# A change to a kernel

A Trainium2 kernel in raw Bass. Each change is traced through the code before it is run; then its result is given, and at the end why.

## The inputs

From the reference program:

~~~python
D_MODEL = 1024
BATCH = 1
SEQ = 256
DEPTH = 2
GRID_W = 64
CTX_LEN = 256
N_EVEN = (DEPTH + 1) // 2
N_ODD = DEPTH // 2
H_A = 4
DK_A = 128
DV_A = 128
H_B = 4
DK_B = 64
DV_B = 128
CONV_W = 3
CHUNK = 32
MIX_W = H_A * DV_A + H_B * DV_B
N_HEADS_C = 8
N_KV_C = 2
GROUP_C = N_HEADS_C // N_KV_C
HEAD_DIM = 128
AXIS_DIM = HEAD_DIM // 2
Q_BLOCK = 128
ROPE_THETA = 10000.0
D_QKV_C = (N_HEADS_C + 2 * N_KV_C) * HEAD_DIM
D_FF = ((8 * D_MODEL // 3 + 255) // 256) * 256
AB_SPLIT = (H_A * DK_A, H_A * DV_A, H_A * DV_A, H_A * DK_A, H_A * DK_A,
            2 * H_B * DK_B, H_B * DV_B, H_B * DV_B, 4 * H_B)
D_AB_IN = sum(AB_SPLIT)
CHUNK_2 = 64
N_MIXERS = 2
N_CONV_LAYERS = (DEPTH + 1) // 2
N_GDN_LAYERS = DEPTH // 2
CONV_WIDTH = 3
GDN_HEADS = 8
GDN_HEAD_DIM = D_MODEL // GDN_HEADS
GDN_QK_DIM = GDN_HEADS * GDN_HEAD_DIM
GDN_V_DIM = GDN_HEADS * GDN_HEAD_DIM
GDN_CONV_WIDTH = 4
GDN_IN_DIM = 2 * GDN_QK_DIM + 2 * GDN_V_DIM + 2 * GDN_HEADS
N_GROUPS = 8
TOP_K = 2
def setup_inputs(seed=0):
    out = dict(first_inputs(seed))
    for name, value in second_inputs(seed + 1).items():
        if name != "x":
            out[name + "_2"] = value
    return out
def setup_inputs(seed=0):
    import zlib
    import numpy as np
    out = dict(_drawn_inputs(seed))
    spreads = {}
    factors = {'hgrn_lb': 3.114,
     'ab_out_g': 4.707,
     'attn_qk_g': 8.0,
     'gdn_norm_w_2': 32.196,
     'moe_group_b_2': 4.625,
     'moe_expert_b_2': 13.532}
    for name, (base, spread) in spreads.items():
        noise = np.random.default_rng([zlib.crc32(name.encode()), seed]).standard_normal(out[name].shape)
        drawn = base * np.exp(spread * noise) if base else spread * noise
        out[name] = __import__('jax').numpy.asarray(drawn.astype(out[name].dtype))
    for name, factor in factors.items():
        out[name] = (out[name] * factor).astype(out[name].dtype)
    return out
~~~

## The kernel

This version passes the check below. Parts that the changes do not touch are left out, as marked.

~~~python
from contextlib import ExitStack
import numpy as np
import concourse.bass as bass
from concourse import mybir
F32 = mybir.dt.float32
ALU = mybir.AluOpType
ACT = mybir.ActivationFunctionType
AX_X = mybir.AxisListType.X
P = 128
D = 1024
KC = D // P
SEQ = 256
# ... lines 13 to 61 left out
class Counts:
    def __init__(self):
# ... lines 64 to 67 left out
        self.normed = 0
# ... lines 69 to 80 left out
def build(nc, I, out):
    ctx = ExitStack()
    with ctx:
        def sb(name, shape):
            return ctx.enter_context(nc.sbuf_tensor(name, shape, F32))
        made = {}
        def sem(name):
            if name not in made:
                made[name] = ctx.enter_context(nc.semaphore(name))
            return made[name]
        ps = ctx.enter_context(nc.psum_tensor("ps", [P, 8, 512], F32))
        y_bank = ps[:, 0:4, :]
        ring = sb("ring", [P, SLOTS, UNIT])
        x_sb = sb("x_sb", [P, 4, D])
        hT = sb("hT", [P, KC, NT])
        h = sb("h", [P, 2, D])
        v_scale = sb("v_scale", [P, D])
        v_shift = sb("v_shift", [P, D])
        v_gate = sb("v_gate", [P, D])
        v_tmp = sb("v_tmp", [P, D])
        junk = sb("junk", [P, D])
# ... lines 102 to 105 left out
        rounds_i = ctx.enter_context(nc.sbuf_tensor("rounds_i", [P, 1], mybir.dt.int32))
        eps_t = sb("eps_t", [P, 1])
        zero_t = sb("zero_t", [P, 512])
        note = sb("note", [1, 1])
        rs = sb("rs", [P, 2])
        ys = sb("ys", [P, 3])
        stat = sb("stat", [P, 6, 8])
# ... lines 113 to 135 left out
        gate = A(4, D)
        o = A(4, D)
# ... lines 138 to 141 left out
        hg_q = [hg_q0[:, 0, :], hg_q0[:, 1, :], halves(v_scale)[:, 0, :], halves(v_scale)[:, 1, :]]
        hg_z = [[hg_z0[:, hh, d, :] for d in range(2)] for hh in range(2)]
        hg_z += [[halves(v)[:, d, :] for d in range(2)] for v in (v_shift, v_tmp)]
# ... lines 145 to 155 left out
        lat_scale, lat_shift = (v.rearrange("p a b -> p (a b)") for v in (T1, T2))
# ... lines 157 to 189 left out
        z_slots = x_sb[:, 0, :]
# ... lines 191 to 218 left out
        g_z = A(2, D)
# ... lines 220 to 224 left out
        g_norm = A(P)
        lv = A(LEVELS, P)
        g_o0, g_o1 = gkb[:, 0], gkb[:, 1]
        quarter = lambda v: v.rearrange("p (a b) -> p a b", a=4)
        two = lambda v: [quarter(v[:, 0:512]), quarter(v[:, 512:1024])]
        LT, AT, DD, DT_, TT, LM = ([None] * 4 for _ in range(6))
        LT[0], AT[0] = A(4, P), A(4, P)
        LT[1], AT[1] = A(4, P), A(4, P)
        LM[1], LM[2], AT[2] = A(4, P), A(4, P), A(4, P)
        DT_[3], TT[3] = A(4, P), A(4, P)
        (DD[0], DT_[0]), (TT[0], LM[0]) = two(h[:, 0, :]), two(h[:, 1, :])
        (DD[1], DT_[1]), TT[1] = two(junk[:, :]), two(v_tmp[:, :])[1]
        (LT[2], DD[2]), (DT_[2], TT[2]) = two(v_scale[:, :]), two(v_shift[:, :])
        (AT[3], LM[3]), (LT[3], DD[3]) = two(x_sb[:, 0, :]), two(x_sb[:, 1, :])
        g_squares = [x_sb[:, 1, :], v_scale[:, :]]
        LM_TURNED = [1, 2, 9, 10]
        def d_ready(lvl, s):
            return (5, 8, 13, 16)[s] if lvl == 1 else 16 + 8 * (lvl - 2) + (3, 4, 7, 8)[s]
        def t_done(lvl, s):
            return (3, 4, 7, 8)[s] if lvl == 1 else 8 * (lvl - 1) + s + 1
        def turned_read(lvl, s):
            return s + 1 if lvl == 1 else 8 * (lvl - 2) + 8 + s + 1
        def step_done(lvl, s):
            return 4 * (lvl - 1) + s + 1
        mod_dram = nc.dram_tensor("mod_dram", [6, 6 * D], F32).ap()
        slot_filled = [sem(f"slot_filled_{s}") for s in range(2 * SLOTS + 1)]
        block_done, gu_evacuated = sem("block_done"), sem("gu_evacuated")
        tp_full, tp_evacuated = sem("tp_full"), sem("tp_evacuated")
        h_ready, x_updated = sem("h_ready"), sem("x_updated")
        constants_loaded, x_loaded = sem("constants_loaded"), sem("x_loaded")
        class Teller:
            def __init__(self, engine):
                self.engine, self.told = engine, {}
            def __call__(self, ins, s):
                self.told[s.name] = self.told.get(s.name, 0) + 1
                ins.then_inc(s, 1)
                self.engine.wait_ge(s, self.told[s.name])
        def slot(s):
            if s == SPARE_SLOT:
                return ring_more[:, 0, :]
            return ring[:, s, :] if s < SLOTS else ring_more[:, s - SLOTS + 1, :]
        def slot_pair(g, u):
            if g == SPARE_SLOT:
                return ring_more[:, 0:3:2, :]
            return ring[:, g:u + 1, :] if g < SLOTS else ring_more[:, g - SLOTS + 1:u - SLOTS + 2, :]
        def slot_two(s):
            return ring[:, s:s + 2, :].rearrange("p s n -> p (s n)").rearrange("p (k n) -> p k n", k=KC)
        SPARE_SLOT = 2 * SLOTS
        OUT_AT = 2
        UP_SLOT = [7, 9, 11, 1]
        GATE_SLOT = [[6, 8, 10, 0], [SPARE_SLOT, 8, 10, 0]]
        DOWN_SLOT = [2, 3, 4, 5]
        ROW = {"l0": 0, "l0c": 1, "l1": 2, "l1c": 3, "b0": 4, "b1": 5}
        PRE = [("l0c", 1, I["norm_g"][0, 2]), ("l0", 1, I["norm_g"][0, 2]),
               ("l1c", 0, I["norm_g"][1, 0]), ("l1", 0, I["norm_g"][1, 0]), ("l1", 1, I["norm_g"][1, 2]),
               ("b0", 0, I["norm_w_2"][0, 0]), ("b0", 1, I["norm_w_2"][0, 2]),
               ("b1", 0, I["norm_w_2"][1, 0]), ("b1", 1, I["norm_w_2"][1, 2])]
        POST = [("l0c", 0, I["norm_g"][0, 1]), ("l0", 0, I["norm_g"][0, 1]),
                ("l0c", 1, I["norm_g"][0, 3]), ("l0", 1, I["norm_g"][0, 3]),
                ("l1", 0, I["norm_g"][1, 1]), ("l1", 1, I["norm_g"][1, 3]),
# ... lines 285 to 290 left out
        GROUPS_PER_LAYER = 6 * D // GROUP
        ADA_B = (2, 2, 2, 2, 2, 1, 1, 1)
        FIRST_GROUPS = 4
        ADA_BEFORE_B = FIRST_GROUPS + 7 + 24
# ... lines 295 to 304 left out
        for i, blocks in enumerate(STEP_BLOCKS):
            g = FIRST_GROUPS + 7 + 3 * i
            early = 3 if i == 7 else 2
            FILLS += [blocks[0], ("ada", g), *blocks[1:early], ("ada", g + 1), ("ada", g + 2), *blocks[early:]]
        FILL_BANK = {f: 4 + (i + 1) % 2 if i < FILLS_BEFORE_SCAN else 5 + i % 2 for i, f in enumerate(FILLS)}
        assert FILLS_BEFORE_SCAN % 2 == 1
        RING_BLOCKS = [f for f in FILLS if f[0] not in ("ada", "rows")]
        BLOCK_NO = {f: 1 + i for i, f in enumerate(RING_BLOCKS)}
# ... lines 313 to 316 left out
        def pairs_by_release():
            reads = [("ada", g) for g in range(FIRST_GROUPS)] + [f for f in FILLS if f[0] != "rows"]
            reads = [weights_of(f) for f in reads + [("ada", g) for g in range(ADA_BEFORE_B, N_ADA)]]
            last = {w: i for i, w in enumerate(reads)}
# ... lines 321 to 329 left out
        FIRST_BANK = (0, 1, 6, 7)
        def spread_view(v, r):
            return ps[:, SPREAD_BANK[v][r]:SPREAD_BANK[v][r] + 2, :].rearrange("p a b -> p (a b)")
# ... lines 333 to 340 left out
        def ada_stores_through(g):
            return sum(ada_group_of(i)[3] for i in range(FIRST_GROUPS, g + 1))
        def row_all(ap1d):
            return ap1d.rearrange("(o n) -> o n", o=1).broadcast_to([P, ap1d.shape[0]])
        block = ctx.enter_context(nc.Block())
        @block.sync
        def _(sp):
# ... lines 348 to 351 left out
            def sp_loop(count):
                if count > 0:
                    with sp.Fori(0, count) as r:
# ... lines 355 to 359 left out
            def fill(s, src, free=None):
                free = free_at[s] if free is None else free
                if ada_free[s] > 0:
                    sp.wait_ge(sem("ada_group_done"), ada_free[s])
                    ada_free[s] = 0
                elif not isinstance(free, int) or free > 0:
                    sp.wait_ge(block_done, free)
# ... lines 367 to 369 left out
                sp.dma_start(dst, src).then_inc(slot_filled[s], 16)
# ... lines 371 to 378 left out
            def fill_two(s, src):
                for each in (s, s + 1):
                    if ada_free[each] > 0:
                        sp.wait_ge(sem("ada_group_done"), ada_free[each])
                        ada_free[each] = 0
                    elif free_at[each] > 0:
                        sp.wait_ge(block_done, free_at[each])
                sp.dma_start(slot_two(s), src.rearrange("(p k) n -> p k n", k=KC)).then_inc(slot_filled[s], 16)
            def ada_groups(count):
                for _ in range(count):
                    name, j, _, _, _, col = ada_group_of(ada_next[0])
                    ada_next[0] += 1
                    s = n.two_slots(PAIRS)
                    fill_two(s, I[name][j][:, col:col + GROUP])
                    ada_free[s] = ada_free[s + 1] = ada_next[0]
# ... lines 394 to 398 left out
            def stream_units(srcs, lasts):
                s = n.two_slots(PAIRS)
                for u, (src, last) in enumerate(zip(srcs, lasts)):
# ... lines 402 to 406 left out
            def mlp(count, units_of):
# ... lines 408 to 421 left out
                for k, (g, u, d) in enumerate(rest):
# ... lines 423 to 437 left out
            def gate_up_load(s, src):
                sp.dma_start(slot(s).rearrange("p (k n) -> p k n", k=KC),
# ... lines 440 to 444 left out
            def first_experts_ahead():
                sp.wait_ge(x_updated, 10)
                experts_ahead(0)
            def experts(l):
# ... lines 449 to 455 left out
                def down_load(s, src):
                    sp.dma_start(slot(s), src.rearrange("(p j) n -> p (j n)", j=2)).then_inc(slot_filled[s], 16)
                sp.wait_ge(block_done, b0 + 2)
                gate_up_load(GATE_SLOT[0][3], I["moe_w_gate_2"][l, 3])
                gate_up_load(UP_SLOT[3], I["moe_w_up_2"][l, 3])
                sp.wait_ge(block_done, b0 + 4)
                down_load(DOWN_SLOT[1], I["moe_w_down_2"][l, 1])
                down_load(DOWN_SLOT[2], I["moe_w_down_2"][l, 2])
                sp.wait_ge(block_done, b0 + 5)
                down_load(DOWN_SLOT[0], I["moe_w_down_2"][l, 0])
                sp.wait_ge(block_done, b0 + 6)
                down_load(DOWN_SLOT[3], I["moe_w_down_2"][l, 3])
                def quad(expert, parity, done):
                    gate_up_load(GATE_SLOT[parity][0], expert("moe_w_gate_2", 0))
                    sp.wait_ge(used_gate_up, done)
                    gate_up_load(UP_SLOT[0], expert("moe_w_up_2", 0))
                    for a in range(1, QUAD):
                        gate_up_load(GATE_SLOT[parity][a], expert("moe_w_gate_2", a))
                        gate_up_load(UP_SLOT[a], expert("moe_w_up_2", a))
                    sp.wait_ge(used_down, done)
                    for a in range(QUAD):
                        down_load(DOWN_SLOT[a], expert("moe_w_down_2", a))
                with sp.Fori(0, QUADS // 2 - 1) as r:
                    for j in range(2):
                        quad(lambda name, a: I[name][l, bass.ds(r * (2 * QUAD) + ((1 + j) * QUAD + a), 1)].rearrange("o a b -> (o a) b"),
                             1 - j, r * 2 + (1 + j + QUADS * l))
                quad(lambda name, a: I[name][l, (QUADS - 1) * QUAD + a], 1, QUADS - 1 + QUADS * l)
                n.block += 1
                n.pos = 0
# ... lines 485 to 491 stand in the diff
            stream_two(w[:, 512:1024], ("v", 3))
            ada_groups(1)
            ada_groups(1)
            stream_units([unit(0), unit(1536)], [("hg", 1), ("hg", 3)])
            ada_groups(1)
            ada_groups(1)
            stream_units([unit(2048)], [("hg", 5)])
            ada_groups(1)
            stream_two(w[:, 1024:1536], ("gate", 3))
            ada_groups(1)
            ada_groups(1)
            stream_units([unit(EH), unit(1536 + EH)], [("hg", 7), ("hg", 9)])
            ada_groups(4)
            ada_groups(2)
            stream_units([unit(2048 + EH)], [("hg", 11)])
            ada_groups(1)
            ada_groups(5)
            stream_two(w[:, 2560:3072], ("qk", 3))
            ada_groups(3)
            ada_groups(1)
            stream_two(w[:, 3072:3584], ("ml_v", 3))
            ada_groups(3)
            ada_groups(2)
            stream_two(w[:, 3584:4096], ("ml_gate", 3))
            ada_groups(1)
            ada_groups(2)
            ada_groups(sum(ADA_B))
# ... lines 519 to 546 left out
            sp.wait_ge(sem("arena_passed_on"), 1)
# ... lines 548 to 550 left out
            for t in range(2):
                sp.wait_ge(x_updated, n.x - 1 + t)
                sp.dma_start(out[0, t * P:(t + 1) * P, :], x_sb[:, 2 + t, :]).then_inc(sem("result_stored"), 16)
            sp.wait_ge(sem("result_stored"), 32)
        @block.gpsimd
        def _(pool):
# ... lines 557 to 562 left out
            def load(dst, src, s):
                loads[s.name] = loads.get(s.name, 0) + 16
                pool.dma_start(dst, src).then_inc(s, 16)
            def arrived(s):
                pool.wait_ge(s, loads[s.name])
            def pre():
# ... lines 569 to 572 left out
                load(v_scale[:, :], row_all(row[(3 * half + 1) * D:(3 * half + 2) * D]), sem("vectors_loaded"))
                load(v_shift[:, :], row_all(row[3 * half * D:(3 * half + 1) * D]), sem("vectors_loaded"))
                load(v_tmp[:, :], row_all(g), sem("vectors_loaded"))
                arrived(sem("vectors_loaded"))
                tell(nc.gpsimd.tensor_scalar(v_scale[:, :], v_scale[:, :], 1.0, None, ALU.add), vec_step)
                tell(nc.gpsimd.tensor_tensor(v_scale[:, :], v_scale[:, :], v_tmp[:, :], ALU.mult), sem("pre_ready"))
            def post():
                which, half, g = POST[made_post[0]]
                if made_post[0] > 0:
                    pool.wait_ge(x_updated, n.x)
                made_post[0] += 1
                row = mod_dram[ROW[which]]
                load(v_gate[:, :], row_all(row[(3 * half + 2) * D:(3 * half + 3) * D]), sem("vectors_loaded"))
                load(v_tmp[:, :], row_all(g), sem("vectors_loaded"))
                arrived(sem("vectors_loaded"))
                tell(nc.gpsimd.tensor_tensor(v_gate[:, :], v_gate[:, :], v_tmp[:, :], ALU.mult), sem("post_ready"))
            for i, c in enumerate((I["c"][0], I["c_ctx"], I["c_2"][0])):
                load(cond[:, i, :], c.rearrange("(p k) -> p k", k=KC), sem("cond_loaded"))
            for dst, src in ((ident, "ident"), (s_le_t, "s_le_t"), (s_ge_t, "s_ge_t")):
                load(dst[:, :], I[src], constants_loaded)
            def group_bias(g):
                name, j, _, m_, _, col = ada_group_of(g)
                b = I[name.replace("_w", "_b")][j]
                src = b[col:col + GROUP].rearrange("(u n) -> u n", u=STRIPS)
                for r in range(m_):
                    load(group_rows[r:r + 97:32, g % 4, :], src, sem(f"ada_bias_loaded_{g % 4}"))
            def group_store(g):
                _, _, _, m_, row, col = ada_group_of(g)
                pool.wait_ge(sem("ada_rows_ready"), g + 1)
                for r in range(m_):
                    pool.dma_start(mod_dram[row + r, col:col + GROUP].rearrange("(u n) -> u n", u=STRIPS),
                                   group_rows[r:r + 97:32, g % 4, :]).then_inc(sem("mod_stored"), 16)
                pool.wait_ge(sem("mod_stored"), 16 * ada_stores_through(g))
                if g + 4 < N_ADA:
                    group_bias(g + 4)
# ... lines 608 to 615 stand in the diff
                group_bias(g + 4)
            tell(nc.gpsimd.memset(w_gates, 0.0), vec_step)
            tell(nc.gpsimd.memset(gate_bias, 0.0), vec_step)
            s = sem("ab_constants")
            load(chunk_masks, I["chunk_masks"], s)
            load(chunk_starts, I["chunk_starts"], s)
            for d in range(2):
                for part in range(2):
                    at = 4 * (2 * d + part)
                    load(w_gates[:, :, part, 32 * d:32 * d + 4],
                         I["ab_w_in"][0][:, 4096 + at:4100 + at].rearrange("(p k) n -> p k n", k=KC), s)
                    load(gate_bias[32 * d:32 * d + 4, part:part + 1],
                         I["ab_gate_b"][0, 2 * d + part].rearrange("(n o) -> n o", o=1), s)
            load(lbs[:, 0:3], I["hgrn_lb"], s)
            load(w_conv, I["ab_conv"], s)
            n.h += 4
            pool.wait_ge(h_ready, n.h)
            for g in range(4, ADA_BEFORE_B):
                if g == 8:
                    post()
                group_store(g)
            pool.wait_ge(sem("ml_rows"), 1)
            load(out_g, row_all(I["ab_out_g"][0]), sem("out_g_loaded"))
            for g in range(ADA_BEFORE_B, N_ADA):
                group_store(g)
            n.h += 4
            pre()
# ... lines 643 to 655 left out
            load(rope, I["rope"], sem("att_constants"))
            for i in range(2):
                load(qk_g[:, i, :], row_all(I["attn_qk_g"][0, i]), sem("att_constants"))
# ... lines 659 to 665 left out
            def router_weights(l):
                s = sem("route_w_loaded")
                load(w_route[:, :, 0:N_GROUPS], I["moe_group_w_2"][l].rearrange("(p k) n -> p k n", k=KC), s)
                load(w_route[:, :, N_GROUPS:ROUTE_W - 1], I["moe_expert_w_2"][l].rearrange("(p k) n -> p k n", k=KC), s)
                load(w_sg, I["shared_gate_w_2"][l].rearrange("(p k) n -> p (k n)", k=KC), s)
                load(route_b[:, 0:N_GROUPS], row_all(I["moe_group_b_2"][l]), s)
                load(route_b[:, N_GROUPS:ROUTE_W - 1], row_all(I["moe_expert_b_2"][l]), s)
# ... lines 673 to 675 left out
            def slot_constants():
                pool.wait_ge(x_updated, n.x)
                load(slot_index, I["slot_index"], sem("slot_constants_loaded"))
                load(round_limits, I["round_limits"], sem("slot_constants_loaded"))
            pre()
            pool.wait_ge(x_updated, n.x)
            load(w_sconv, I["conv_w_2"], sem("sconv_w_loaded"))
# ... lines 683 to 694 left out
            load(w_gconv, I["gdn_conv_w_2"], s)
            load(w_gdn_ba[:, :, :], I["gdn_in_w_2"][0][:, 4096:4112].rearrange("(p k) n -> p k n", k=KC), s)
            load(gdn_vec[:, 0, :], row_all(I["gdn_a_log_2"][0]), s)
            load(gdn_vec[:, 1, :], row_all(I["gdn_dt_bias_2"][0]), s)
            load(g_norm, row_all(I["gdn_norm_w_2"][0]), s)
            load(lv, I["levels"], s)
# ... lines 701 to 712 left out
        def _(pe):
# ... lines 714 to 725 left out
            def products(outs, lhsT_of, slots, start=True, stop=True):
# ... lines 727 to 732 left out
                else:
                    for u, s in enumerate(slots):
# ... lines 735 to 754 left out
            def transposes(srcs, parts=P):
# ... lines 756 to 759 left out
                for j, src in enumerate(srcs):
# ... lines 761 to 770 left out
            def norm_tiles(tiles, between=None):
                for i, _ in enumerate(tiles):
# ... lines 773 to 777 left out
            def mixer_out(tiles, col0, begun=None):
# ... lines 779 to 784 left out
                for i, t in enumerate(tiles):
# ... lines 786 to 792 left out
            def mlp(total, col0, last=True, lead=False):
# ... lines 794 to 811 left out
                def down(i_par, tp_wait, fill_wait, first=False):
# ... lines 813 to 817 left out
                    for t in range(2):
                        for half in range(2):
                            for j in range(2):
                                m = pe.matmul(ps[:, 2 * t + half, :], hidT[:, i_par, j, t * P:(t + 1) * P],
                                              ring[:, s, j * D + half * 512:j * D + (half + 1) * 512],
# ... lines 823 to 859 left out
            def ada_groups(count, bank):
                for _ in range(count):
                    g = ada_next[0]
                    _, _, lo, m_, _, _ = ada_group_of(g)
                    ada_next[0] += 1
                    s = n.two_slots(PAIRS)
                    filled(s)
                    part = slice(STRIP * (g % 2), STRIP * (g % 2) + STRIP)
                    for k in range(KC):
                        for u in range(STRIPS):
                            m = pe.matmul(ps[32 * u:32 * u + m_, bank, part], cond[:, lo:lo + m_, k],
                                          slot_two(s)[:, k, STRIP * u:STRIP * (u + 1)],
                                          start=k == 0, stop=k == KC - 1, skip_group_check=True)
                    m.then_inc(sem("ada_group_done"), 1)
# ... lines 874 to 885 left out
                return ps[:, fill_bank(f, gu_evacuated, n.gu), :]
            def unit_block(f, s, c):
                if c == 0:
                    filled(s)
                outs = ring_bank(f)
                for k in range(KC):
                    m = pe.matmul(outs, ring[:, s, k * EH + c * P:k * EH + (c + 1) * P], hT[:, k, :], start=k == 0, stop=k == KC - 1)
                m.then_inc(block_done, 1)
            def chunk_block(f, s, c):
                if c == 0:
                    filled(s)
                outs = ring_bank(f)
                for k in range(KC):
                    m = pe.matmul(outs, slot_two(s)[:, k, c * P:(c + 1) * P], hT[:, k, :], start=k == 0, stop=k == KC - 1)
                m.then_inc(block_done, 1)
            def token_block(f, s, t):
                if t == 0:
                    filled(s)
                outs = ring_bank(f)
                for k in range(KC):
                    m = pe.matmul(outs, hT[:, k, t * P:(t + 1) * P], slot_two(s)[:, k, :], start=k == 0, stop=k == KC - 1)
                m.then_inc(block_done, 1)
            def conditioning():
                g = ada_next[0]
                ada_groups(1, fill_bank(("ada", g), sem("ada_rows_ready"), g + 1))
            def gate_rows(part):
                bank = fill_bank(("rows", part), sem("ml_gates_read"), part + 1)
# ... lines 913 to 924 stand in the diff
                    for u in range(STRIPS):
                        one = ident[:, 32 * u + r:32 * u + r + 1].broadcast_to([P, P])
                        m = pe.matmul(ps[:, SPREAD_BANK[v][r] + half, STRIP * u:STRIP * (u + 1)], one, group_rows[:, g, :],
                                      start=True, stop=True)
                m.then_inc(sem("vectors_spread"), 1)
            s = n.two_slots(PAIRS)
            for t in range(4):
                b = n.h % 2
                n.h += 1
                pe.wait_ge(h_ready, n.h)
                if t >= 2:
                    pe.wait_ge(tp_evacuated, n.tp)
                else:
                    pe.wait_ge(sem("spread_read"), 2)
                for half in range(2):
                    transposes([h[:, b, 4 * half + kk::KC] for kk in range(4)])
                pe.wait_ge(tp_evacuated, n.tp)
                token_block(("v", t), s, t)
                if t % 2 == 1:
                    conditioning()
            s = n.two_slots(PAIRS)
            for j in range(6):
                if j == 4:
                    s = n.two_slots(PAIRS)
                unit_block(("hg", j), s + (j == 2 or j == 3), j % 2)
                if j % 2 == 1:
                    conditioning()
# ... lines 952 to 1044 left out
            for hd in range(MLSTM_HEADS):
# ... lines 1046 to 1053 left out
                for d in range(2):
# ... lines 1055 to 1061 left out
                    ada_groups(ADA_B[i], 5 - d)
# ... lines 1063 to 1215 left out
            def shared_down(i, tp0):
# ... lines 1217 to 1219 left out
                for t in range(2):
                    for half in range(2):
                        for j in range(2):
                            m = pe.matmul(ps[:, 2 * t + half, :], hidT[:, i, j, t * P:(t + 1) * P],
                                          ring[:, s, j * D + half * 512:j * D + (half + 1) * 512],
                                          start=False, stop=False, skip_group_check=True)
                m.then_inc(block_done, 1)
            def moe(l):
# ... lines 1228 to 1264 left out
                def one_round(c, parity, landed, last=False):
# ... lines 1266 to 1295 left out
                    for half in range(2):
                        for j in range(2):
                            for a in range(QUAD):
                                m = pe.matmul(ps[a * CAP:(a + 1) * CAP, 4 + half, :], q_hidT[:, j, a * CAP:(a + 1) * CAP],
                                              slot(DOWN_SLOT[a])[:, j * D + half * 512:j * D + (half + 1) * 512],
# ... lines 1301 to 1474 left out
        def _(act):
# ... lines 1476 to 1486 left out
            def root_of_norm():
                n.normed += 1
                act.wait_ge(sem("mean_square"), n.normed)
                tell(nc.scalar.activation(rs[:, 0:1], rs[:, 0:1], ACT.Sqrt), sem("rms_ready"))
# ... lines 1491 to 1501 left out
            def update_tiles(tiles, block_of):
                nc.scalar.preload_act_table(ACT.Sqrt)
                for i, t in enumerate(tiles):
                    update_tile(i, block_of(i))
            def update_tile(i, complete):
# ... lines 1507 to 1510 left out
                tell(nc.scalar.activation(junk[:, :], yt, ACT.Square, scale=float(D) ** -0.5,
                                          accum_out=ys[:, 0:1]), sem("act_step"))
                tell(nc.scalar.activation(ys[:, 1:2], ys[:, 0:1], ACT.Sqrt, bias=eps_t[:, :]), sem("y_rms_ready"))
# ... lines 1514 to 1517 left out
            def update_and_norm(blocks):
                nc.scalar.preload_act_table(ACT.Sqrt)
                for i, t in enumerate(LAT):
# ... lines 1521 to 1530 left out
            def mlp(total, last=True, ahead=None, updated=True):
# ... lines 1532 to 1543 left out
                for r in act_loop(pairs):
                    for j in range(2):
                        sigmoid(0, r * 6 + (b0 + 3 * (j + 1)))
                        turn(j, r * 2 + (tp0 + j + 1))
                        sigmoid(1, r * 6 + (b0 + 3 * (j + 1) + 1))
                for i in range(2 * pairs, total):
                    if i + 1 < total:
                        sigmoid(0, b0 + 3 * (i + 1))
                    if ahead is not None:
                        nc.scalar.preload_act_table(ACT.Sqrt)
                        root_of_norm()
                    turn(i % 2, tp0 + i + 1)
                    if i + 1 < total:
                        sigmoid(1, b0 + 3 * (i + 1) + 1)
                tell.told["sig_ready"] = told + 2 * total
                tell.told["tp_evacuated"] = tp0 + total
                n.block += 3 * total
                n.tp += total
                n.gu += 2 * total
                b1 = n.block
                if ahead is not None:
                    root_of_norm()
                    for i, t in enumerate(ahead if updated else ()):
                        n.h += 1
                        turned(t)
                        update_tile(i, b1)
                elif last:
# ... lines 1571 to 1582 stand in the diff
                    evacuate(hT[:, 4 * half:4 * half + 4, t * P:(t + 1) * P])
            def block(f):
                act.wait_ge(block_done, BLOCK_NO[f])
                act.wait_ge(gu_evacuated, BLOCK_NO[f] - 1)
                return fill_view(f)
            def sigmoids(i):
                hd, d = divmod(i, 2)
                if i >= 2:
                    act.wait_ge(sem("hg_out"), i - 1)
                tell(nc.scalar.activation(T1[:, d, :], hg_z[hd][d], ACT.Sigmoid), sem("act_step"))
                tell(nc.scalar.activation(hg_z[hd][d], hg_z[hd][d], ACT.Sigmoid, scale=-1.0), sem("hg_sig"))
            def decays(i):
                d = i % 2
                nc.scalar.preload_act_table_set("natural_log_exp_and_others")
                act.wait_ge(sem("hg_f"), i + 1)
                tell(nc.scalar.activation(T1[:, d, :], T1[:, d, :], ACT.Ln), sem("hg_log"))
                act.wait_ge(sem("hg_d1"), i + 1)
                tell(nc.scalar.activation(E1[:, d, :], E4[:, d, :], ACT.Exp), sem("act_step"))
                tell(nc.scalar.activation(E2[:, d, :], E4[:, d, :], ACT.Exp, scale=-1.0), sem("act_step"))
                tell(nc.scalar.activation(E3[:, d, :], T2[:, d, :], ACT.Exp), sem("act_step"))
                tell(nc.scalar.activation(E4[:, d, :], T1[:, d, :], ACT.Exp), sem("hg_exp"))
            def hg_block(j):
                part, hd = divmod(j - 6, 2)
                dst = hg_q[2 + hd] if part == 0 else hg_z[2 + hd][part - 1]
                nc.scalar.copy(dst, block(("hg", j))).then_inc(gu_evacuated, 1)
            def ml_v_block(t):
                nc.scalar.copy(ml_v[:, t, :], block(("ml_v", t))).then_inc(gu_evacuated, 1)
# ... lines 1610 to 1622 left out
            for i in range(8):
# ... lines 1624 to 1652 left out
                elif i == 4:
                    act.wait_ge(sem("exp_input"), 2)
                    tell(nc.scalar.activation(rows_c, rows_c, ACT.Exp, scale=-1.0), sem("act_step"))
                    tell(nc.scalar.activation(rows_c, rows_c, ACT.Ln, bias=1.0), sem("ml_log"))
                elif i == 5:
                    ml_v_block(0)
                    act.wait_ge(sem("ml_m"), 1)
                    tell(nc.scalar.activation(rows_b, rows_b, ACT.Exp, scale=-1.0), sem("ml_em"))
# ... lines 1661 to 1672 left out
            for i in range(8):
                for si in range(4):
# ... lines 1675 to 1677 left out
                    tell(nc.scalar.activation(w, w, ACT.Exp, scale=-1.0), sem("ml_exp"))
            nc.scalar.preload_act_table(ACT.Sqrt)
            act.wait_ge(sem("ab_ms"), 1)
            tell(nc.scalar.activation(msum[:, 0, :, :], msum[:, 0, :, :], ACT.Sqrt), sem("ab_rms"))
# ... lines 1682 to 1685 left out
            nc.scalar.preload_act_table(ACT.Sqrt)
# ... lines 1687 to 1708 left out
            def head_roots(i, heads):
                act.wait_ge(sem("at_ms"), i + 1)
                tell(nc.scalar.activation(astat[:, 0, 0:heads], astat[:, 0, 0:heads], ACT.Sqrt), sem("at_rms"))
# ... lines 1712 to 1737 left out
            nc.scalar.preload_act_table(ACT.Exp)
            def exp_of(i):
                act.wait_ge(sem("at_max"), i + 1)
                tell(nc.scalar.activation(prob[:, i % 2, :], ps[:, 4 + i % 2, :], ACT.Exp, scale=float(P) ** -0.5,
                                          bias=smax[:, i % 2, 1:2], accum_out=smax[:, i % 2, 2:3]), sem("at_exp"))
# ... lines 1743 to 1759 left out
            def moe(l):
# ... lines 1761 to 1776 left out
                for t in range(2):
                    act.wait_ge(sem("rt_shifted"), 2 * l + t + 1)
                    tell(nc.scalar.activation(rt1[:, t, 0:N_GROUPS], rt1[:, t, 0:N_GROUPS], ACT.Exp, accum_out=rt1[:, t, 8:9]), sem("act_step"))
# ... lines 1780 to 1820 left out
            def squared(i):
                part, t = divmod(i, 2)
                if i >= 2:
                    act.wait_ge(sem("gd_ms"), i - 1)
                tell(nc.scalar.activation(g_squares[t], gtok[:, t, 8 * part:8 * part + 8, :].rearrange("p a b -> p (a b)"),
                                          ACT.Square), sem("gd_sq"))
            for c in range(24):
# ... lines 1828 to 1833 left out
                if c == 4:
                    act.wait_ge(sem("gd_ba_read"), 1)
                    tell(nc.scalar.activation(g_t[:, 1, :], g_t[:, 1, :], ACT.Sigmoid), sem("act_step"))
                    tell(nc.scalar.activation(g_t[:, 3, :], g_t[:, 3, :], ACT.Exp, scale=-1.0), sem("act_step"))
                    tell(nc.scalar.activation(g_t[:, 3, :], g_t[:, 3, :], ACT.Ln, bias=1.0), sem("act_step"))
# ... lines 1839 to 1841 left out
                if c in (10, 11, 18, 19):
                    squared({10: 0, 11: 1, 18: 2, 19: 3}[c])
            act.wait_ge(sem("gd_ms"), 5)
            tell(nc.scalar.activation(stat[:, 0:4, :], stat[:, 0:4, :], ACT.Sqrt), sem("gd_rms"))
# ... lines 1846 to 1864 left out
            nc.scalar.preload_act_table(ACT.Sqrt)
# ... lines 1866 to 1883 left out
            for t in range(2):
                act.wait_ge(sem("gd_oms"), t + 1)
                tell(nc.scalar.activation(stat[:, 4, :], stat[:, 4, :], ACT.Sqrt), sem("gd_orms"))
# ... lines 1887 to 1892 left out
        def _(dve):
# ... lines 1894 to 1898 left out
            def do(ins):
                tell(ins, step)
# ... lines 1901 to 1907 left out
            def squares(t):
# ... lines 1909 to 1911 left out
                do(V.tensor_tensor_reduce(out=h[:, b, :], in0=x_sb[:, t, :], in1=x_sb[:, t, :], scale=1.0 / D,
                                          scalar=0.0, op0=ALU.mult, op1=ALU.add, accum_out=rs[:, 0:1]))
                tell(V.tensor_scalar(rs[:, 0:1], rs[:, 0:1], EPS, None, ALU.add), sem("mean_square"))
            def norm_tile(t, first, squared=False):
                if not squared:
                    squares(t)
                b = n.h % 2
                n.normed += 1
                dve.wait_ge(sem("rms_ready"), n.normed)
                do(V.reciprocal(rs[:, 1:2], rs[:, 0:1]))
# ... lines 1922 to 1924 left out
                do(V.scalar_tensor_tensor(out=h[:, b, :], in0=x_sb[:, t, :], scalar=rs[:, 1:2], in1=v_scale[:, :],
# ... lines 1926 to 1930 left out
            def update_tile(t, i):
# ... lines 1932 to 1936 left out
                do(V.reciprocal(ys[:, 2:3], ys[:, 1:2]))
                do(V.scalar_tensor_tensor(out=yt, in0=yt, scalar=ys[:, 2:3], in1=v_gate[:, :],
                                          op0=ALU.mult, op1=ALU.mult))
                tell(V.tensor_tensor(x_sb[:, t, :], x_sb[:, t, :], yt, ALU.add), x_updated)
                n.x += 1
            def norm_tiles(tiles):
                for k, t in enumerate(tiles):
                    norm_tile(t, k == 0)
            def update_tiles(tiles):
                for i, t in enumerate(tiles):
                    update_tile(t, i)
            def update_and_norm():
                for i, t in enumerate(LAT):
# ... lines 1950 to 1955 left out
            def mlp(total, tiles, last=True, ahead=None):
# ... lines 1957 to 1975 left out
                        hidden(i % 2, t, sg0 + k + 1, sg0 + k + 1)
                tell.told["sig_seen"] = sg0 + 2 * total
                tell.told["gu_evacuated"] = gu0 + 2 * total
                n.gu += 2 * total
                n.block += 3 * total
                n.tp += total
                if ahead is not None:
                    for k, t in enumerate(ahead):
                        norm_tile(t, k == 0, squared=k == 0)
                if last:
                    update_tiles(tiles)
            do(V.memset(eps_t[:, :], EPS))
            do(V.memset(ones_t[:, :], 1.0))
            do(V.memset(junk[:, :], 0.0))
            for b in FIRST_BANK:
                do(V.memset(ps[:, b, :], 0.0))
            tell(V.memset(zero_t[:, :], 0.0), sem("zero_ready"))
            dve.wait_ge(sem("cond_sig_ready"), 1)
            tell(V.tensor_tensor(cond[:, :, :], cond[:, :, :], cond_sig[:, :, :], ALU.mult), sem("cond_ready"))
            ada_next = [0]
            def ada_rows(count, bank):
                g0 = ada_next[0]
                ada_next[0] += count
                dve.wait_ge(sem("ada_group_done"), g0 + count)
                for g in range(g0, g0 + count):
                    m_ = ada_group_of(g)[3]
                    dve.wait_ge(sem(f"ada_bias_loaded_{g % 4}"), 16 * ada_rows_through(g))
# ... lines 2003 to 2024 stand in the diff
                scale, shift = (v_scale[:, :], v_shift[:, :]) if t < 2 else (lat_scale, lat_shift)
                do(V.scalar_tensor_tensor(out=h[:, b, :], in0=x_sb[:, t, :], scalar=stat[:, 2, t:t + 1], in1=scale,
                                          op0=ALU.mult, op1=ALU.mult))
                tell(V.tensor_tensor(h[:, b, :], h[:, b, :], shift, ALU.add), h_ready)
                n.h += 1
                n.tp += 2
                h_turned[b] = n.tp
            do(V.memset(v_tok[:, :, :, 128:129], 1.0))
            gates_seen = 0
            def block(f):
                dve.wait_ge(block_done, BLOCK_NO[f])
                dve.wait_ge(gu_evacuated, BLOCK_NO[f] - 1)
                return fill_view(f)
            def conditioning(g):
                ada_rows(1, FILL_BANK[("ada", g)])
            def forget_gates(i):
                hd, d = divmod(i, 2)
                lb, om = lbs[:, 4, d, hd:hd + 1], lbs[:, 5, d, hd:hd + 1]
                dve.wait_ge(sem("hg_sig"), i + 1)
                do(V.tensor_scalar(hg_z[hd][d], hg_z[hd][d], om, None, ALU.mult))
                tell(V.tensor_scalar(T1[:, d, :], T1[:, d, :], om, lb, ALU.mult, ALU.add), sem("hg_f"))
            def log_decays(i):
                d = i % 2
                dve.wait_ge(sem("hg_log"), i + 1)
                along = slice(None) if d == 0 else slice(None, None, -1)
                do(V.tensor_tensor_scan(T2[:, d, along], chunk_starts, T1[:, d, along], 0.0, ALU.mult, ALU.add))
# ... lines 2051 to 2102 left out
            def rows_turned():
# ... lines 2104 to 2108 left out
                tell(V.tensor_copy(note[:, :], eps_t[0:1, :]), sem("ml_rows"))
# ... lines 2110 to 2126 left out
            do(V.reciprocal(lbs[:, 3], lbs[:, 3]))
# ... lines 2128 to 2146 left out
            for i in range(8):
# ... lines 2148 to 2162 left out
                g = FIRST_GROUPS + 7 + 3 * i
# ... lines 2164 to 2214 left out
            for hd in range(MLSTM_HEADS):
                dve.wait_ge(sem("ml_scores"), hd + 1)
                for d in range(2):
# ... lines 2218 to 2232 left out
                    ada_rows(ADA_B[i], 5 - d)
# ... lines 2234 to 2248 left out
                    do(V.reciprocal(dn, dn))
# ... lines 2250 to 2262 left out
            do(V.reciprocal(msum[:, 1, :, :], msum[:, 0, :, :]))
            for t in range(4):
                for i, ot in enumerate((o[:, t, 0:512], o_ml[:, t, :])):
# ... lines 2266 to 2288 left out
            def head_scaled(xin, heads, i):
                st0, st1 = astat[:, 0, 0:heads], astat[:, 1, 0:heads]
                dve.wait_ge(sem("at_rms"), i + 1)
                do(V.reciprocal(st1, st0))
# ... lines 2293 to 2340 left out
            for i in range(16):
# ... lines 2342 to 2345 left out
                do(V.reciprocal(sm[:, 3:4], sm[:, 2:3]))
# ... lines 2347 to 2404 left out
            def gates_of(l, t):
# ... lines 2406 to 2409 left out
                do(V.reciprocal(one[:, 10:11], one[:, 10:11]))
# ... lines 2411 to 2414 left out
            def moe(l):
# ... lines 2416 to 2457 left out
                def one_round(c, ranks, q):
# ... lines 2459 to 2477 left out
                    V.tensor_copy(z_slots[:, 512:D], ps[:, 5, :]).then_inc(S("z_hi"), 1)
# ... lines 2479 to 2542 left out
            def squares_summed(i):
                part, t = divmod(i, 2)
                dve.wait_ge(sem("gd_sq"), i + 1)
                tell(V.tensor_reduce(stat[:, 2 * t + part, :], g_squares[t].rearrange("p (a b) -> p a b", a=8), AX_X, ALU.add), sem("gd_ms"))
# ... lines 2547 to 2563 left out
            tell(V.tensor_scalar(stat[:, 0:4, :], stat[:, 0:4, :], EPS, None, ALU.add), sem("gd_ms"))
            dve.wait_ge(sem("gd_rms"), 1)
            do(V.reciprocal(stat[:, 0:4, :], stat[:, 0:4, :]))
            do(V.tensor_scalar(stat[:, 0:3:2, :], stat[:, 0:3:2, :], float(P) ** -0.5, None, ALU.mult))
            for t in range(2):
                beta = per_head(g_t[:, 1, 8 * t:8 * t + 8])
                do(V.tensor_tensor(kn[t], kn[t], per_head(stat[:, 2 * t + 1, :]), ALU.mult))
                do(V.tensor_tensor(gkb[:, t], kn[t], beta, ALU.mult))
                tell(V.tensor_tensor(qn[t], qn[t], per_head(stat[:, 2 * t, :]), ALU.mult), sem("gd_norm"))
# ... lines 2573 to 2632 left out
            for t, ot in enumerate((g_o0, g_o1)):
# ... lines 2634 to 2636 left out
                do(V.tensor_reduce(stat[:, 4, :], sq8, AX_X, ALU.add))
                tell(V.tensor_scalar(stat[:, 4, :], stat[:, 4, :], 1.0 / P, EPS, ALU.mult, ALU.add), sem("gd_oms"))
# ... lines 2639 to 2645 left out
                do(V.reciprocal(stat[:, 5, :], stat[:, 4, :]))
                do(V.tensor_tensor(ot, ot, per_head(stat[:, 5, :]), ALU.mult))
# ... lines 2648 to 2654 left out
def kernel(**inputs):
# ... lines 2656 to 2671 left out
    out = nc.dram_tensor("out_0", (1, SEQ, D), F32, kind="ExternalOutput").ap()
# ... lines 2673 to 2675 left out
~~~

## The check

Each version is built for the chip and then run in the instruction-level simulator with its race detector on. The run must end, and the outputs must be finite and agree with the reference within bounds. A version can fail by a data race, a semaphore race, a deadlock, NaN or inf, wrong values, a read of memory that it has not written, or a refusal by the build. The simulator fills memory that was never written with NaN and refuses most reads of bytes that still belong to an earlier tile.

## Change 1, to the kernel above

~~~diff
--- before.py
+++ after.py
@@ -485,7 +485,12 @@
                 sp.wait_ge(used_gate_up, QUADS * (l + 1))
                 for s in range(SLOTS):
                     free_at[s] = n.block if s in DOWN_SLOT else 0
-            ada_groups(FIRST_GROUPS)
+            def tokens(i, src):
+                sp.dma_start(x_sb[:, 2 * i:2 * i + 2, :], src.rearrange("(t p) d -> p t d", p=P)).then_inc(x_loaded, 16)
+            ada_groups(FIRST_GROUPS - 1)
+            tokens(0, I["ctx"][0])
+            ada_groups(1)
+            tokens(1, I["x"][0])
             w = I["ab_w_in"][0]
             def unit(at):
                 return kmajor(w[:, at:at + EH])
@@ -608,8 +613,6 @@
             pool.wait_ge(sem("zero_ready"), 1)
             for g in range(4):
                 group_bias(g)
-            for i, src in enumerate((I["ctx"][0], I["x"][0])):
-                load(x_sb[:, 2 * i:2 * i + 2, :], src.rearrange("(t p) d -> p t d", p=P), x_loaded)
             load(v_tmp[:, :], row_all(I["norm_g"][0, 0]), sem("vectors_loaded"))
             for g in range(4):
                 pool.wait_ge(sem("vectors_spread"), g + 1)
@@ -913,12 +916,10 @@
                 for k in range(KC):
                     m = pe.matmul(ps[0:ROWS, bank, :], w_gates[:, k, part, :], hT[:, k, :], start=k == 0, stop=k == KC - 1)
                 m.then_inc(sem("ml_gates"), 1)
-            for g in range(2):
+            for g in range(4):
                 ada_groups(1, FIRST_BANK[g])
-            pe.wait_ge(constants_loaded, 48)
-            for g in range(4):
-                if g < 2:
-                    ada_groups(1, FIRST_BANK[g + 2])
+                if g == 0:
+                    pe.wait_ge(constants_loaded, 48)
                 v, half = divmod(g, 2)
                 pe.wait_ge(sem("ada_rows_ready"), g + 1)
                 for r in (1, 0):
@@ -1571,12 +1572,15 @@
                     update_tiles(LAT, lambda i: b1)
             act.wait_ge(sem("cond_loaded"), 48)
             tell(nc.scalar.activation(cond_sig[:, :, :], cond[:, :, :], ACT.Sigmoid), sem("cond_sig_ready"))
-            act.wait_ge(sem("mean_square"), 1)
-            tell(nc.scalar.activation(stat[:, 1, 0:4], stat[:, 0, 0:4], ACT.Sqrt, scale=1.0 / D, bias=eps_t[:, :]), sem("rms_ready"))
+            nc.scalar.preload_act_table(ACT.Sqrt)
             act.wait_ge(sem("vectors_spread"), 2)
             nc.scalar.copy(v_shift[:, :], spread_view(0, 1)).then_inc(sem("spread_read"), 1)
             nc.scalar.copy(lat_shift, spread_view(0, 0)).then_inc(sem("spread_read"), 1)
-            n.normed = 1
+            for i in range(2):
+                act.wait_ge(sem("mean_square"), i + 1)
+                tell(nc.scalar.activation(stat[:, 1, 2 * i:2 * i + 2], stat[:, 0, 2 * i:2 * i + 2], ACT.Sqrt, scale=1.0 / D, bias=eps_t[:, :]),
+                     sem("rms_ready"))
+            n.normed = 2
             for t in range(4):
                 n.h += 1
                 for half in range(2):
@@ -2003,22 +2007,29 @@
                     part = slice(STRIP * (g % 2), STRIP * (g % 2) + STRIP)
                     at = group_rows[0:96 + m_, g % 4, :]
                     tell(V.tensor_tensor(at, at, ps[0:96 + m_, bank, part], ALU.add), sem("ada_rows_ready"))
-            dve.wait_ge(x_loaded, 32)
-            for t in range(4):
-                do(V.tensor_tensor_reduce(out=h[:, 0, :], in0=x_sb[:, t, :], in1=x_sb[:, t, :], scale=1.0,
-                                          scalar=0.0, op0=ALU.mult, op1=ALU.add, accum_out=stat[:, 0, t:t + 1]))
-            tell(V.tensor_copy(note[:, :], eps_t[0:1, :]), sem("mean_square"))
-            dve.wait_ge(sem("rms_ready"), 1)
-            do(V.reciprocal(stat[:, 2, 0:4], stat[:, 1, 0:4]))
-            n.normed = 1
-            for g in range(4):
+            def squared(i):
+                dve.wait_ge(x_loaded, 16 * i + 16)
+                for t in (2 * i, 2 * i + 1):
+                    do(V.tensor_tensor_reduce(out=h[:, 0, :], in0=x_sb[:, t, :], in1=x_sb[:, t, :], scale=1.0,
+                                              scalar=0.0, op0=ALU.mult, op1=ALU.add, accum_out=stat[:, 0, t:t + 1]))
+                tell(V.tensor_copy(note[:, :], eps_t[0:1, :]), sem("mean_square"))
+            def first_scale(r, dst):
+                dve.wait_ge(sem("rms_ready"), 2 - r)
+                do(V.reciprocal(stat[:, 2, 2 - 2 * r:4 - 2 * r], stat[:, 1, 2 - 2 * r:4 - 2 * r]))
+                do(V.scalar_tensor_tensor(out=dst, in0=spread_view(1, r), scalar=1.0, in1=v_tmp[:, :], op0=ALU.add, op1=ALU.mult))
+            for g in range(3):
                 ada_rows(1, FIRST_BANK[g])
+            squared(0)
+            ada_rows(1, FIRST_BANK[3])
+            squared(1)
+            n.normed = 2
             dve.wait_ge(sem("vectors_spread"), 4)
             dve.wait_ge(sem("vectors_loaded"), 16)
-            for r, dst in ((1, v_scale[:, :]), (0, lat_scale)):
-                do(V.scalar_tensor_tensor(out=dst, in0=spread_view(1, r), scalar=1.0, in1=v_tmp[:, :], op0=ALU.add, op1=ALU.mult))
+            first_scale(1, v_scale[:, :])
             dve.wait_ge(sem("spread_read"), 2)
             for t in range(4):
+                if t == 2:
+                    first_scale(0, lat_scale)
                 b = n.h % 2
                 if h_turned[b]:
                     dve.wait_ge(tp_full, h_turned[b])
~~~

### Trace

1. The hunks in order.
 - SP: `tokens(i, src)` loads `x_sb[:, 2i:2i+2, :]` with `x_loaded` += 16. The four ada fills are split 3, then tokens 0, then 1, then tokens 1.
 - Pool: the two `x_sb` loads, which also incremented `x_loaded`, are removed.
 - PE: the first four ada groups now run one per trip, banks `FIRST_BANK = (0, 1, 6, 7)`. The `constants_loaded` wait moves after group 0.
 - ACT: a Sqrt table preload is added, the v_shift and lat_shift copies come first, then two Sqrts over `stat[:, 0, 2i:2i+2]`. `mean_square` and `rms_ready` count to 2.
 - DVE: `squared(i)` waits for `x_loaded` 16 and then 32. `first_scale` handles `stat[:, 2]` by halves, and the latent half moves to t == 2.

2. Shapes and engines of the new loads. Each moves [128, 2, 1024] fp32 to SBUF from SP with no cast and no transpose, so HWDGE may issue it. Token tiles 0 and 1 come from `ctx`, 2 and 3 from `x`, the same mapping as the removed Pool loop. `x_sb` has no earlier writer in the printed start. The operands are legal.

3. SP waits. `fill_two` waits only for `ada_group_done` at `ada_free` or for `block_done` at `free_at`. `DOWN_SLOT` up to 5, `UP_SLOT` up to 11 and `SPARE_SLOT = 2 * SLOTS` point to SLOTS = 6, three pairs. Fills 0, 1 and 2 take pairs 0, 1 and 2. Fill 3 reuses pair 0 and waits for `ada_group_done >= 1`. That increment comes from PE after `slot_filled` of pair 0 and the conditioning inputs. Neither depends on the tokens.

4. Can the cycle SP, PE, DVE close on itself? PE group 0 needs fill 0; DVE `ada_rows` 0 gives `ada_rows_ready` 1; PE spreads. Groups 1 and 2 follow the same way. DVE then needs `x_loaded >= 16`, which tokens 0 supplies after three fills. Fill 3 needs only group 0. PE group 3 needs fill 3, then DVE row 3, which follows `squared(0)`. `squared(1)` needs tokens 1, issued after fill 3. ACT needs `vectors_spread >= 2`, reached after spread 1, before any token work. No cycle appears.

5. What exactly can satisfy `dve.wait_ge(x_loaded, 16 * i + 16)` at i = 0? The increments are `sp.dma_start(x_sb[:, 2 * i:2 * i + 2, :], ...).then_inc(x_loaded, 16)`, twice. Between the two, SP issues fill 3 behind a wait for `ada_group_done >= 1`. SP never waits for `x_loaded`, and DVE sends nothing back after `squared(0)` that SP waits for before tokens 1. So both token loads can be in flight on one semaphore.

6. Does the common SP queue order them? The Trainium skill's DMA page says the semaphore counts up to 16 engines that finish independently. It says completion is not FIFO per issuing engine, and two DMAs in flight on one semaphore can let a wait pass before the earlier one has landed. With 128 partitions each load uses 16 engines. Suppose 12 engines of tokens 0 have posted and 4 engines that finished their share of both loads have posted again. The value is 16 while four engines' shares of tiles 0 and 1 are missing. `squared(0)` then reads `x_sb[:, 0, :]` with nothing ordering it behind the whole load. The threshold 16 can be met by increments of two different DMAs.

7. Does something else order tokens 0 before `squared(0)`? DVE has finished `ada_rows` for groups 0 to 2, thus `ada_group_done >= 3` and `slot_filled` of pairs 0 to 2. Those fills were issued before tokens 0, and their completion says nothing of a later load. Fill 3's completion is not waited for either before `squared(0)`. The suspicion stands. The second wait, 32, is the full total of both loads and is sound. In the old code only 32 was waited for.

8. PE bank order. Old code issued groups 2 and 3 two trips ahead; now group g is written before spread g and after spread g-1. Spread g waits for `ada_rows_ready >= g + 1`, so DVE has read bank `FIRST_BANK[g]`. Old spread 0 ran with groups 1 and 2 unread in banks 1 and 6, and old spread 1 with groups 2 and 3 unread in banks 6 and 7. Later issue of groups 2 and 3 could collide only with v = 0 spreads in banks 6 or 7, which that old order kept clear. Two writes by PE also land in issue order. `constants_loaded` 48 still precedes the first read of `ident` in the spread. This closes.

9. Root counts. ACT i = 0 waits for `mean_square >= 1` and roots columns 0:2; i = 1 waits for 2 and roots 2:4. `first_scale(1)` waits for `rms_ready >= 1` and takes 0:2; `first_scale(0)` waits for 2 and takes 2:4. The loop reads `stat[:, 2, t:t + 1]` with t = 0, 1 before the second half and t = 2, 3 after it. Both engines set `n.normed = 2`, so the next norm waits for 3 on each. `eps_t` precedes `mean_square` on DVE. The counts close.

10. The late read at t == 2: `spread_view(1, 0)` is now read after `h_ready` 1 and 2, so PE may already run the transposes and `token_block` for t = 0, 1. The v blocks use banks 4 and 5 by `FILL_BANK`. The transposes' banks and `SPREAD_BANK` are in left-out lines, so an overlap cannot be decided here. `v_tmp` is reloaded by Pool in `post()` only after `h_ready` reaches 4, and `first_scale(0)` precedes `h_ready` 3, so that operand closes. `lat_scale` is written before t = 2 uses it.

11. The ACT move: `v_shift` and `lat_shift` copies still wait for `vectors_spread >= 2` and still give `spread_read` 2 before DVE's loop. They depend on PE alone. The preload comes after the Sigmoid and before the Sqrts, so it only moves the table switch.

12. Weighing. The certain structural fault is the intermediate wait for 16 on `x_loaded`, which two unordered DMAs both raise. It is met at `squared(0)`, before the late `spread_view(1, 0)` read, whose banks are unseen. The stale data that it may admit is a consequence; the detector should name the semaphore first. The forecast is a semaphore race.

Verdict before the run: it fails with a semaphore race (chance of passing: 13 in 100).

### Result

The version failed with a semaphore race.

~~~text
SemaphoreRace: DVE (I-9245) waits for semaphore $120 x_loaded >= 16, which can be met by SP (I-55) (incremented it to 16) and also by SP (I-59) (incremented it to 32): on hardware the wait may pass after either.
~~~

## Trying a fix

Steps 5 and 6 found it: I-55 is tokens 0 and I-59 tokens 1, both raising x_loaded ($120), while DVE's I-9245 in `squared(0)` waits for 16. Each load needs its own semaphore; making SP wait between them would also work but would serialize the loads.

~~~diff
--- before.py
+++ after.py
@@ -252,5 +252,5 @@
         tp_full, tp_evacuated = sem("tp_full"), sem("tp_evacuated")
         h_ready, x_updated = sem("h_ready"), sem("x_updated")
-        constants_loaded, x_loaded = sem("constants_loaded"), sem("x_loaded")
+        constants_loaded, x_loaded = sem("constants_loaded"), [sem(f"x_loaded_{i}") for i in range(2)]
         class Teller:
             def __init__(self, engine):
@@ -487,5 +487,5 @@
                     free_at[s] = n.block if s in DOWN_SLOT else 0
             def tokens(i, src):
-                sp.dma_start(x_sb[:, 2 * i:2 * i + 2, :], src.rearrange("(t p) d -> p t d", p=P)).then_inc(x_loaded, 16)
+                sp.dma_start(x_sb[:, 2 * i:2 * i + 2, :], src.rearrange("(t p) d -> p t d", p=P)).then_inc(x_loaded[i], 16)
             ada_groups(FIRST_GROUPS - 1)
             tokens(0, I["ctx"][0])
@@ -2009,5 +2009,5 @@
                     tell(V.tensor_tensor(at, at, ps[0:96 + m_, bank, part], ALU.add), sem("ada_rows_ready"))
             def squared(i):
-                dve.wait_ge(x_loaded, 16 * i + 16)
+                dve.wait_ge(x_loaded[i], 16)
                 for t in (2 * i, 2 * i + 1):
                     do(V.tensor_tensor_reduce(out=h[:, 0, :], in0=x_sb[:, t, :], in1=x_sb[:, t, :], scale=1.0,
~~~

Each semaphore now has one DMA and one wait, for its whole 16, so no other increment can satisfy either wait. One more semaphore is held, and a left-out use of `x_loaded` would break the build, though no printed line has one. The larger risk is the second fault of step 10: the late read of `spread_view(1, 0)` may share a bank with PE's transposes. The printed lines do not decide it, but passing is likelier. Chance of passing: 77 in 100.

The patched version passed the check.

The run confirms that a semaphore per token load removes the race; the patched version was not run on a chip. The patch cures the fault: each wait now needs the whole 16 of its own load. It gives up one semaphore and no overlap, since SP still issues both loads without waiting for either. The bank overlap that the forecast feared from left-out lines did not show in this run.

## Why change 1 failed

For a wait for at least a count that is met by the increment of a DMA in flight, an uncounted increment is safe only when it is ordered after the wait or after the increments that the wait counted. The message states the failed condition; the Trainium skill's DMA page, on completion that is not FIFO, supports it. By that page a chip could square stale `x_sb` data (not run). Before the change, DVE waited only for 32, the sum of both loads.

The trace in hindsight. The forecast of the trace was right. Steps 5 and 6 decided it, and step 7 correctly ruled out any other order. Step 8 closes rightly, but its argument about the v = 0 spreads leaves out one case: group 3 now also follows spread 2, a v = 1 spread. That closes too, because its half 0 sits in `SPREAD_BANK[1][r]`, at most bank 6 when half 1 needs the next of eight banks, while group 3 writes bank 7. Step 10 left the late `spread_view(1, 0)` read open on left-out bank lines. The patched version keeps that read and passes, which settles it for the checker but not for a chip.

To carry over. When one wait for the total of two DMAs is split into a wait per DMA, check whether both can be in flight on one semaphore; if so, give each DMA its own semaphore, or issue the second only after the first has completed or after the smaller wait has passed. One queue that issues both does not give that order.
